# A change to a kernel

A Trainium2 kernel in raw Bass. Each change is traced through the code before it is run; then its result is given, and at the end why.

## The inputs

From the reference program:

~~~python
D_MODEL = 1024
BATCH = 1
SEQ = 256
DEPTH = 2
CHUNK = 64
Q_BLOCK = 128
MLA_HEADS = 8
MLA_NOPE = 64
MLA_ROPE = 32
MLA_V = 64
MLA_Q_RANK = 256
MLA_KV_RANK = 128
ROPE_THETA = 10000.0
CONV_GROUPS = 4
CONV_GROUP_WIDTH = 64
CONV_CH = CONV_GROUPS * CONV_GROUP_WIDTH
CONV_WIDTH = 3
SB_HEADS = 4
SB_HEAD_DIM = 64
SB_WIDTH = SB_HEADS * SB_HEAD_DIM
D_MIX = MLA_HEADS * MLA_V + CONV_CH + SB_WIDTH
IN_SIZES = (MLA_Q_RANK, MLA_KV_RANK, MLA_ROPE,
            CONV_CH, CONV_CH, CONV_CH,
            SB_WIDTH, SB_WIDTH, SB_WIDTH)
IN_COLS = sum(IN_SIZES)
IN_SPLITS = tuple(int(v) for v in np.cumsum(IN_SIZES)[:-1])
PEER_HEADS = 8
PEER_N_KEYS = 128
PEER_N_EXPERTS = PEER_N_KEYS * PEER_N_KEYS
PEER_D_KEY = 256
PEER_HALF = PEER_D_KEY // 2
PEER_TOPK = 16
PEER_TOKEN_BLOCK = 128
LN_EPS = 1e-5
RMS_EPS = 1e-6
DEEPNORM_ALPHA = (2.0 * DEPTH) ** 0.25
DEEPNORM_BETA = (8.0 * DEPTH) ** -0.25
NEG_INF = -1e30
GRID_W = 64
CTX_LEN = 256
HEAD_DIM = 64
N_Q_HEADS = 8
def setup_inputs(seed=0):
    out = dict(first_inputs(seed))
    for name, value in second_inputs(seed + 1).items():
        if name != "x":
            out[name + "_2"] = value
    return out
def setup_inputs(seed=0):
    import zlib
    import numpy as np
    out = dict(_drawn_inputs(seed))
    spreads = {}
    factors = {'q_norm_g': 8.0,
     'kv_norm_g': 8.0,
     'norm_pre_mix_2': 2.801,
     'norm_post_mix_2': 2.749,
     'norm_post_ffn_2': 2.94,
     'sink_2': 64.0}
    for name, (base, spread) in spreads.items():
        noise = np.random.default_rng([zlib.crc32(name.encode()), seed]).standard_normal(out[name].shape)
        drawn = base * np.exp(spread * noise) if base else spread * noise
        out[name] = __import__('jax').numpy.asarray(drawn.astype(out[name].dtype))
    for name, factor in factors.items():
        out[name] = (out[name] * factor).astype(out[name].dtype)
    return out
~~~

## The kernel

This version passes the check below. Parts that the changes do not touch are left out, as marked.

~~~python
import math
from contextlib import ExitStack
import numpy as np
import concourse.bass as bass
from concourse import mybir
P = 128
D = 1024
DC = D // P
S = 256
NT = S // P
LAYERS = 2
ALPHA = (2.0 * LAYERS) ** 0.25
# ... lines 13 to 16 left out
RH = ROPE // 2
# ... lines 18 to 21 left out
KEYS, TOPK, PH = 128, 16, 8
SETS = 2 * PH
PICKS = PH * TOPK
# ... lines 25 to 29 left out
NF = FF // P
MODC = 32
CONST = {}
# ... lines 33 to 39 stand in the diff
def constants():
    c = np.zeros((P, NCONST), np.float32)
    def put(name, a):
        lo, hi = CONST[name]
        c[:, lo:hi] = np.asarray(a, np.float32).reshape(P, hi - lo)
    i = np.arange(P)
    put("ident", np.eye(P))
    put("ones", np.ones((P, P)))
    put("later", (i[:, None] > i[None, :]))
    put("sbmask", (i[:, None] < i[None, :]))
    m = np.zeros((P, 2 * P))
    m[:P // 2, P + P // 2:] = -1e30
    put("chunkmask", m)
    q = np.arange(S)
    w = np.where(np.abs(q[:, None] - q[None, :]) <= 128, 0.0, -1e30)
    put("window", w.reshape(NT, P, S).transpose(1, 0, 2))
    a = 2 * np.pi * np.outer(q, q) / S
    cs = np.concatenate([np.cos(a), np.sin(a)], 1) / math.sqrt(S * 64)
    put("dft", cs.reshape(NT, P, 2 * S).transpose(1, 0, 2))
    j = np.arange(64)
    b = 2 * np.pi * np.outer(j, j) / 64
    cc = np.zeros((2, P, P))
    for h in range(2):
        cc[0, h * 64:h * 64 + 64, h * 64:h * 64 + 64] = np.cos(b)
        cc[1, h * 64:h * 64 + 64, h * 64:h * 64 + 64] = -np.sin(b)
    put("dftc", cc.transpose(1, 0, 2))
    f = np.float32(10000.0) ** (-np.arange(16, dtype=np.float32) / 16)
    ang = np.concatenate([(q // 64).astype(np.float32)[:, None] * f, (q % 64).astype(np.float32)[:, None] * f], 1)
    for name, fn in (("cos2", np.cos), ("sin2", np.sin)):
        put(name, fn(ang.astype(np.float64)).reshape(NT, P, 32).transpose(1, 0, 2))
# ... lines 70 to 75 stand in the diff
    ALU, ACT, AX = mybir.AluOpType, mybir.ActivationFunctionType, mybir.AxisListType
    ctx = ExitStack()
    with ctx:
        ctx.enter_context(nc.allow_non_contiguous_dma(reason="small vectors and column blocks of weights"))
        def sb(name, shape, dt=f32):
            return ctx.enter_context(nc.sbuf_tensor(name, shape, dt))
# ... lines 82 to 87 left out
        X = sb("X", [P, NT, D])
        XC = sb("XC", [P, NT, D])
        XN = sb("XN", [P, NT, D])
        HT = sb("HT", [P, DC, S])
        HN = sb("HN", [P, NT, D])
        W = sb("W", [P, NW, WC])
        RING = sb("RING", [P, NR, D])
# ... lines 95 to 104 stand in the diff
        VC0 = sb("VC0", [P, NT, P])
        KC1 = XC[:, 0, :].rearrange("p (v s) -> p v s", v=4)
        VC1 = XC[:, 1, 0:NT * P].rearrange("p (t s) -> p t s", t=NT)
        COS = sb("COS", [P, NT, RH])
        SIN = sb("SIN", [P, NT, RH])
# ... lines 110 to 123 left out
        PS8 = sb("PS8", [P, PH])
        ACTS = sb("ACTS", [P, PICKS])
        IDX = sb("IDX", [P, NG], u32)
# ... lines 127 to 133 stand in the diff
            return K_[:, lo:hi]
# ... lines 135 to 140 stand in the diff
        K1 = carve(1536, 1536).rearrange("p (t h n) -> p t h n", t=NT, h=H1)
        S1 = carve(0, 3072)
        V1 = carve(3072, 1024).rearrange("p (t h n) -> p t h n", t=NT, h=H1)
# ... lines 144 to 161 left out
        SS = [carve(at, 2048).rearrange("p (u n) -> p u n", u=SETS) for at in (4096, 0)]
        TM = carve(6144, 1024)
        CD = carve(8192, GHEADS * 256)
        EQ = carve(10240, GP * TOPK)
        SKN = carve(12288, 2048).rearrange("p (h e n) -> p h e n", h=PH, e=2)
        SKT = XN[:, :, :].rearrange("p t n -> p (t n)").rearrange("p (u n) -> p u n", u=SETS)
        TV = carve(12288, GSETS * TOPK).rearrange("p (u k) -> p u k", u=GSETS)
        TI = carve(12416, GSETS * TOPK).bitcast(u32).rearrange("p (u k) -> p u k", u=GSETS)
        TIF = carve(12544, GSETS * TOPK).rearrange("p (u k) -> p u k", u=GSETS)
# ... lines 171 to 175 left out
        SLOT = [RING[:, s, :] for s in range(NR)] + [carve(16384 - (NG - s) * D, D) for s in range(NR, NG)]
# ... lines 177 to 185 left out
        for who, nb in (("l", 4), ("c", 2)):
            at = 8704
            S2_[who] = carve(at, H2 * nb * P).rearrange("p (h n) -> p h n", h=H2)
            at += H2 * nb * P
            PT2_[who] = carve(at, 4 * nb * P).rearrange("p (r b n) -> p r b n", r=4, b=nb)
            at += 4 * nb * P
            SG_[who] = carve(at, 512).rearrange("p (r n) -> p r n", r=2)
            WB_[who] = carve(at + 512, 512).rearrange("p (c n) -> p c n", c=4)
        GU = carve(0, NF * S).rearrange("p (f s) -> p f s", f=NF)
        RB = 7
        BK = [ctx.enter_context(nc.psum_tensor(f"bank{i}", [P, 512], f32)) for i in range(RB)]
        OB = ctx.enter_context(nc.psum_tensor("obank", [P, 512], f32))
        filled = sem("filled")
# ... lines 199 to 211 left out
        def mark(kind, p):
            if (kind, p) not in marks:
                marks[kind, p] = sem(f"{kind}_{p}")
            return marks[kind, p]
        banks, order = {}, []
        by_count = {"V": 0, "A": 0}
        def wait_full(eng, name):
            n = banks[name][0]
            eng.wait_ge(filled, n + 1)
            return BK[n % RB]
        def wait_empty(eng, *names):
            for name in names:
                _, by, count = banks[name]
                eng.wait_ge(emptied[by], count)
        stream = []
        passes_b = ["b0", "b1"]
        score_order = [("pq", 0), ("pq", 1), ("pq", 2), ("ps", (0, 0)), ("pq", 3), ("ps", (0, 1)),
                       ("pq", 4), ("pq", 5), ("pq", 6), ("ps", (0, 2)), ("pq", 7), ("ps", (0, 3))] + \
# ... lines 230 to 235 stand in the diff
            for before, q in zip(groups, groups[1:]):
                events += [("mr", q), ("mc", before)]
            return events + [("mc", groups[-1])]
        block = ctx.enter_context(nc.Block())
        @block.tensor
        def _(pe):
            passed = [0]
            chunks = []
            def open_bank(name, by):
                n = len(order)
                if n >= RB:
                    wait_empty(pe, order[n - RB])
                by_count[by] += 1
                banks[name] = (n, by, by_count[by])
                order.append(name)
                return BK[n % RB]
            def weight(src):
                n = len(chunks)
                k, cols = src.shape[1], src.shape[2]
                view = W[:, n % NW, 0:k * cols].rearrange("p (k c) -> p k c", k=k)
                e = {"src": src, "dst": view, "n": n, "free": None}
                chunks.append(e)
                stream.append(e)
                pe.wait_ge(w_landed[n % NW], 16 * (n // NW + 1))
                return view
            def last_read(mm, closing):
                if closing:
                    mm.then_inc(filled, 1)
                    chunks[-1]["free"] = (filled, closing)
                else:
                    passed[0] += 1
                    mm.then_inc(w_passed, 1)
                    chunks[-1]["free"] = (w_passed, passed[0])
# ... lines 269 to 275 left out
            def transposes(name, by, parts, rows=P):
                b = open_bank(name, by)
                for j, a in enumerate(parts):
                    mm = pe.transpose(b[0:rows, j * P:(j + 1) * P], a, ident)
                mm.then_inc(filled, 1)
            def cols_of(w_, c0, n, k=DC):
                return w_.rearrange("(k p) n -> p k n", p=P)[:, :, c0:c0 + n]
            def by_tokens(name, by, w, cols, hT, closing=True):
                b = open_bank(name, by)
# ... lines 285 to 289 left out
                last_read(mm, banks[name][0] + 1)
            def by_columns(name, by, w, hT):
                b = open_bank(name, by)
                for j in range(2):
                    for k in range(DC):
                        mm = pe.matmul(b[:, j * S:(j + 1) * S], w[:, k, j * P:(j + 1) * P], hT[:, k, :],
                                       start=(k == 0), stop=(k == DC - 1))
                last_read(mm, banks[name][0] + 1)
            def pace(beside, k):
                k = int(k)
                if beside is not None:
                    pe.wait_ge(slots_free, 2 * (1 + beside * NT * 2 * (PICKS // NG) + k))
# ... lines 302 to 351 stand in the diff
                    transposes(("hT", p, i, c2), by[c2 % 2],
                               [XN[:, t, (2 * c2 + j) * P:(2 * c2 + j + 1) * P] for j in range(2) for t in range(NT)])
            def wait_hT(p, i):
                wait_empty(pe, *[("hT", p, i, c2) for c2 in range(4)])
            def block1(l):
                p = f"b{l}"
                if l == 1:
                    pace(0, NT * 2 * (PICKS // NG))
# ... lines 360 to 362 left out
                def wch(c0, n):
                    return weight(win[:, :, c0:c0 + n])
# ... lines 365 to 368 left out
                for name, c0, by in (("cb", 416, "A"), ("cc", 672, "A"), ("ch", 928, "V"), ("sq", 1184, "A"), ("sk", 1440, "A")):
                    by_columns((name, p), by, wch(c0, 256), HT)
# ... lines 371 to 375 left out
                for i, (kt, qt) in enumerate(((0, 0), (1, 1), (0, 1))):
                    b = open_bank(("z", p, i), "A")
# ... lines 378 to 380 left out
                    mm.then_inc(filled, 1)
                w = weight(d["w_uq"][l].rearrange("(k p) n -> p k n", p=P))
                wait_empty(pe, ("lt", p, 0), ("lt", p, 1))
                for t in range(NT):
                    for j, (c0, n) in enumerate(((0, 5 * QK), (5 * QK, 3 * QK))):
                        b = open_bank(("uq", p, t, j), "A")
                        for k in range(2):
                            mm = pe.matmul(b[:, 0:n], LTT[:, k, t * P:(t + 1) * P], w[:, k, c0:c0 + n],
                                           start=(k == 0), stop=(k == 1))
                        if t == NT - 1 and j == 1:
                            last_read(mm, banks["uq", p, t, j][0] + 1)
                        else:
                            mm.then_inc(filled, 1)
                w = weight(d["w_ukv"][l].rearrange("(k p) n -> p k n", p=P))
                for t in range(NT):
                    for j in range(2):
                        b = open_bank(("ukv", p, t, j), "V")
                        mm = pe.matmul(b[:, :], LTT[:, 2, t * P:(t + 1) * P], w[:, 0, j * 512:(j + 1) * 512],
                                       start=True, stop=True)
                        if t == NT - 1 and j == 1:
                            last_read(mm, banks["ukv", p, t, j][0] + 1)
                        else:
                            mm.then_inc(filled, 1)
                pe.wait_ge(mark("spm", p), 1)
                for i in range(3):
                    b = open_bank(("cs", p, i), "V")
                    mm = pe.matmul(b[:, :], const("later"), SP[:, i * 512:(i + 1) * 512], start=True, stop=(i < 2))
                    if i == 2:
                        mm = pe.matmul(b[:, :], const("ones"), SP[:, 512:1024], start=False, stop=True)
                    mm.then_inc(filled, 1)
# ... lines 411 to 418 left out
                for t in range(NT):
                    per = 4 // (t + 1)
                    for i in range(H1 // per):
                        b = open_bank(("s", p, t, i), "V")
# ... lines 423 to 426 left out
                        mm.then_inc(filled, 1)
                pe.wait_ge(mark("sw", p), 1)
                wait_empty(pe, ("sv", p))
                b = open_bank(("so", p), "V")
# ... lines 431 to 433 left out
                for h in range(SBH):
                    c = slice(h * SBD, (h + 1) * SBD)
                    o_ = b[:, 256 + h * SBD:256 + (h + 1) * SBD]
                    pe.matmul(o_, ES[:, 512 + h * P:512 + (h + 1) * P], SV[:, 1, c], start=True, stop=False)
# ... lines 438 to 444 stand in the diff
                    per = 4 // (t + 1)
                    for i in range(H1 // per):
# ... lines 447 to 449 left out
                for t in range(NT):
                    b = open_bank(("mo", p, t), "V")
                    for h in range(H1):
                        for kt in range(t + 1):
                            at = t * 1024 + (h * (t + 1) + kt) * P
                            mm = pe.matmul(b[:, h * VD:(h + 1) * VD], PT1[:, at:at + P], V1[:, kt, h, :],
                                           start=(kt == 0), stop=(kt == t))
                    mm.then_inc(filled, 1)
                wo = d["w_o"][l].rearrange("(k p) n -> p k n", p=P)
                pe.wait_ge(mark("co", p), 1)
                for i, (c0, c1) in enumerate(((0, 128), (256, 384), (512, 640))):
                    transposes(("cT", p, i), "VA"[i % 2],
                               [XN[:, t, c:c + P] for c in (c0, c1) for t in range(NT)])
                pe.wait_ge(mark("conv", p), 1)
                for j in range(4):
                    w = weight(wo[:, :, j * 256:(j + 1) * 256])
# ... lines 466 to 469 left out
                if l == 0:
                    ada_columns("b0", d["ada_w"][0], [0], range(4, 8))
                ada_early(l, 2)
                load([(SKN[:, :, 0, :], d["peer_k1"][l].rearrange("h n d -> n h d")),
                      (SKN[:, :, 1, :], d["peer_k2"][l].rearrange("h n d -> n h d"))],
                     mark("skn", p), (filled, len(order)))
# ... lines 476 to 485 left out
                def scores(t, i):
                    wait_empty(pe, ("pq", p, 2 * i), ("pq", p, 2 * i + 1), ("kk", p, i))
                    b = open_bank(("ps", p, t, i), "A")
# ... lines 489 to 491 left out
                    mm.then_inc(filled, 1)
                for what, n in score_order:
                    if what == "pq":
                        by_columns(("pq", p, n), "A", weight(wq[:, :, n * 256:(n + 1) * 256]), HT)
# ... lines 496 to 502 stand in the diff
                modulated(p, 0, 1, VA)
                win = d["w_in_2"][l].rearrange("(k p) n -> p k n", p=P)
                todo = ["kv"] if kv_only else ["q0", "q1", "kv", "u0", "u1"]
                at = {"q0": 0, "q1": 256, "kv": 512, "u0": 768, "u1": 1024}
                for i, name in enumerate(todo):
                    w = weight(win[:, :, at[name]:at[name] + 256])
# ... lines 509 to 512 left out
                if not kv_only:
# ... lines 514 to 517 left out
                    dft = const("dft").rearrange("p (t n) -> p t n", t=NT)
                    for c in range(4):
                        b = open_bank(("pf", p, c), "A")
# ... lines 521 to 523 left out
                        mm.then_inc(filled, 1)
# ... lines 525 to 533 left out
                for i in range(2):
                    b = open_bank(("mw", p, i), V)
                    for j in range(4):
                        c, e = 2 * i + j // 2, j % 2
                        mm = pe.matmul(b[:, j * P:(j + 1) * P], const("dftc")[:, e * P:(e + 1) * P], WB[:, c, :],
                                       start=True, stop=True)
                    mm.then_inc(filled, 1)
                wait_empty(pe, *[(n, p, i) for n in ("qT", "kT") for i in range(2)])
                nb = 4 if who == "l" else 2
                for t in range(NT):
                    for h in range(H2):
                        v = 2 * (h // 4) + h % 2
                        b = open_bank(("s", p, t, h), V)
# ... lines 547 to 550 left out
                        mm.then_inc(filled, 1)
                    if t == 0:
                        wait_empty(pe, *[("pf", p, c) for c in range(4)], ("mw", p, 0), ("mw", p, 1))
                        for i in range(2):
                            b = open_bank(("fo", p, i), "A")
# ... lines 556 to 560 left out
                            mm.then_inc(filled, 1)
# ... lines 562 to 585 left out
                for j in range(4):
                    w = weight(wo[:, :, j * 256:(j + 1) * 256])
# ... lines 588 to 593 left out
                for c in range(NF // 2):
                    bs = []
                    for g, src in enumerate((wg, wu)):
                        w = weight(src[:, :, c * 256:(c + 1) * 256])
                        if c == 0 and g == 0:
                            wait_hT(p, 2)
                        for j in range(2):
                            if g == 0:
                                bs.append(open_bank(("gu", p, 2 * c + j), "V"))
                            for k in range(DC):
                                mm = pe.matmul(bs[j][:, g * S:(g + 1) * S], w[:, k, j * P:(j + 1) * P], HT[:, k, :],
                                               start=(k == 0 and g == 0), stop=(k == DC - 1 and g == 1),
                                               skip_group_check=True)
                            if g == 1 and j == 0:
                                mm.then_inc(filled, 1)
                        last_read(mm, g == 1 and banks["gu", p, 2 * c + 1][0] + 1)
                wd = d["w_down_2"][l].rearrange("(c k p) n -> c p k n", p=P, k=2)
                bs = [open_bank(("dn", p, t, hf), V) for t in range(NT) for hf in range(2)]
                wait_empty(pe, ("gu", p, NF - 1))
                for c in range(NF // 2):
                    w = weight(wd[c])
                    for t in range(NT):
                        for hf in range(2):
                            for k in range(2):
                                mm = pe.matmul(bs[2 * t + hf][:, :], GU[:, 2 * c + k, t * P:(t + 1) * P],
                                               w[:, k, hf * 512:(hf + 1) * 512],
                                               start=(c == 0 and k == 0), stop=(c == NF // 2 - 1 and k == 1))
                            if c == NF // 2 - 1 and (t, hf) != (1, 1):
                                mm.then_inc(filled, 1)
                    last_read(mm, c == NF // 2 - 1 and banks["dn", p, 1, 1][0] + 1)
# ... lines 624 to 626 left out
            pe.wait_ge(mark("cact", "all"), 1)
            ada_columns("b0", d["ada_w"][0], [0], range(4))
            pe.wait_ge(vectors, 16 * 17)
            transposes(("col", 0), "A", [CIN[:, s, :] for s in range(4)])
# ... lines 631 to 644 stand in the diff
            load_rows(d["ln2_g"][1], d["ln2_b"][1])
            block2("l0", 0, "l")
            block2("l1", 1, "l")
        @block.sync
        def _(sp):
            sp.dma_start(K_[:, :], d["consts"]).then_inc(consts_in, 16)
            sp.wait_ge(mark("cleared", "all"), 1)
            for r, c in enumerate((d["c"][0], d["c_2"][0], d["c_ctx_2"])):
                sp.dma_start(CIN[8 * r:8 * r + 8, 4, :], c.rearrange("(r c) -> r c", c=P)).then_inc(conditions, 16)
            chunks = [e for e in stream if "dst" in e]
            for e in stream:
# ... lines 656 to 658 left out
                if "dst" in e:
# ... lines 660 to 662 left out
                    sp.dma_start(e["dst"], e["src"]).then_inc(w_landed[n % NW], 16)
                else:
                    if e["after"]:
                        sp.wait_ge(*e["after"])
                    for dst, src in e["pairs"]:
                        sp.dma_start(dst, src).then_inc(e["landed"], 16)
# ... lines 669 to 672 left out
        def _(gp):
            gp.memset(FENCE[:, :], 0.0)
            gp.wait_ge(mark("cleared", "all"), 1)
            for s, (a, pq, pk, cw) in enumerate((("ada_b", "q_norm_g", "kv_norm_g", "conv_w"),) * 2):
# ... lines 677 to 686 left out
            for l in range(LAYERS):
                p = f"b{l}"
                for t in range(NT):
                    for table, first, many in ((0, 0, GP), (0, GP, GP), (1, 0, PICKS)):
# ... lines 691 to 694 left out
                        with gp.Fori(0, many // NG) as i:
                            for hf in range(2):
# ... lines 697 to 699 left out
                                               EX[:, t, bass.ds(i * NG + (first + hf * GH), GH)]).then_inc(staged, 1)
                                gp.wait_ge(staged, n + 1)
                                gp.tensor_tensor(FENCE[:, :], FENCE[:, :], FENCE[:, :], ALU.add)
# ... lines 703 to 709 stand in the diff
            def do(ins, s=chain):
                n[s.name] = n.get(s.name, 0) + 1
                ins.then_inc(s, 1)
                last[0] = (s, n[s.name])
            def settle():
                eng.wait_ge(*last[0])
            def looped(s, times):
                n[s.name] = n.get(s.name, 0) + times
# ... lines 718 to 723 left out
        def _(act):
            do, settle, _, n = stepper(act, a_step)
            A = act.activation
            def free(name, ins):
                do(ins, emptied["A"])
                assert n[emptied["A"].name] == banks[name][2] and banks[name][1] == "A", name
            def copy(name, out_, src=None, scale=1.0):
                b = wait_full(act, name)
                free(name, A(out_, b[:, :] if src is None else src(b), ACT.Copy, scale=scale))
# ... lines 733 to 735 left out
            def modulate(p, i, chunks=(1, 3)):
                m, sh = MODS[p], (0 if i == 0 else 16)
                for c2 in chunks:
                    b = wait_full(act, ("hT", p, i, c2))
                    for j in range(2):
                        c = 2 * c2 + j
# ... lines 742 to 769 stand in the diff
                copy(("kl", p), QL[:, :, 256:LAT], lambda b: two(b[:, :])[:, :, 0:160])
                copy(("cb", p), CB, lambda b: two(b[:, :]))
# ... lines 772 to 787 left out
                do(A(ES, ES, ACT.Ln, bias=const("one")), mark("L", p))
                for t in range(NT):
                    for j, (c0, w) in enumerate(((0, 5 * QK), (5 * QK, 3 * QK))):
                        copy(("uq", p, t, j), Q1[:, t, c0:c0 + w], lambda b: b[:, 0:w])
# ... lines 792 to 796 left out
                for t in range(NT):
                    act.wait_ge(mark("smax", p), t + 1)
                    w = (t + 1) * P
                    for h in range(H1):
# ... lines 801 to 815 stand in the diff
                    root(p, i)
                for event in events[3:]:
                    ada_event(*event)
# ... lines 819 to 825 left out
                for what, n_ in score_order:
                    if what == "pq":
                        copy(("pq", p, n_), PQ[:, 2 * n_:2 * n_ + 2, :], lambda b: two(b[:, :]))
                        continue
                    t, i = n_
# ... lines 831 to 838 stand in the diff
                    do(A(GW[:, t, :], GW[:, t, :], ACT.Exp), mark("te", p))
                    act.wait_ge(mark("dots", p), t + 1)
                    do(A(ACTS[:, :], ACTS[:, :], ACT.Gelu), mark("gelu", p))
                alongside(NT)
                root(p, 5)
            def block2(p, l, who, kv_only=False):
# ... lines 845 to 847 left out
                halves = (0, 1) if both else (1,)
# ... lines 849 to 860 left out
                for i in halves:
# ... lines 862 to 864 left out
                for i in halves:
# ... lines 866 to 885 left out
                for i in halves:
# ... lines 887 to 894 left out
                for f in range(NF):
# ... lines 896 to 898 left out
                    do(A(SG[:, f % 2, :], b[:, 0:S], ACT.Silu), mark("sg", p))
# ... lines 900 to 902 left out
                        for hf in range(2):
                            copy(("dn", p, t, hf), XN[:, t, hf * 512:(hf + 1) * 512])
# ... lines 905 to 928 stand in the diff
            do(A(SIN[:, :, :], ANG[:, 0, :, :], ACT.Sin), mark("tables", "all"))
            block1(0, next_layer)
# ... lines 931 to 935 left out
        def _(ve):
            do, settle, looped, n = stepper(ve, v_step)
            def free(name, ins):
                do(ins, emptied["V"])
                assert n[emptied["V"].name] == banks[name][2] and banks[name][1] == "V", name
            def copy(name, out_, src=None):
                b = wait_full(ve, name)
                free(name, ve.tensor_copy(out_, b[:, :] if src is None else src(b)))
# ... lines 944 to 947 left out
            def stats(p, i, src, eps, rms, parts=None):
                if parts is None:
                    parts = ST6
                    for t in range(NT):
                        for hf in range(2):
                            do(ve.bn_stats(ST6[:, t, hf, :], src[:, t, hf * 512:(hf + 1) * 512]))
# ... lines 954 to 967 left out
            def normalise(p, i, src, eps, rms, dst, done):
                stats(p, i, src, eps, rms)
                for t in range(NT):
                    if rms:
                        ins = ve.tensor_scalar(dst[:, t, :], src[:, t, :], RSD[:, t, 0:1], None, ALU.mult)
                    else:
                        ins = ve.tensor_scalar(dst[:, t, :], src[:, t, :], MV[:, t, 0:1], RSD[:, t, 0:1],
# ... lines 975 to 986 left out
            def finish_mod(p, src_pass, col, half, norm, who):
                m, r, h = MODS[p], (0, 24)[half], half * 16
                wait_empty(ve, *[("mc", src_pass, q) for q in range(4 * half, 4 * half + 4)])
                do(ve.tensor_tensor(MC[:, m, h:h + 8], CR[:, who, h:h + 8], COLV[:, col, r:r + 8], ALU.add))
                c = slice(h + 8, h + 16)
                do(ve.scalar_tensor_tensor(out=MC[:, m, c], in0=CR[:, who, c], scalar=1.0, in1=COLV[:, col, r + 8:r + 16],
                                           op0=ALU.add, op1=ALU.add), v_step if norm else mark("mod", p))
                settle()
                if norm:
                    do(ve.tensor_tensor(MC[:, m, c], MC[:, m, c], COLV[:, col, 48 + 8 * half:56 + 8 * half], ALU.mult),
                       mark("mod", p))
                    settle()
            def over_tiles(row, width=D):
                return row.rearrange("p (o n) -> p o n", o=1).to_broadcast([P, NT, width])
# ... lines 1001 to 1010 left out
            def angles():
                ve.wait_ge(consts_in, 16)
                ve.wait_ge(vectors, 16 * 17)
                a, b, k, pf = ANG[:, 0, :, :], ANG[:, 1, :, :], ANG[:, 2, :, :], ANG[:, 3, :, 0]
                do(ve.tensor_copy(pf, POS[:, :]))
                settle()
                do(ve.tensor_tensor(a, ANG[:, 3, :, 0:1].to_broadcast([P, NT, RH]),
                                    const("invf").rearrange("p (o n) -> p o n", o=1).to_broadcast([P, NT, RH]), ALU.mult))
# ... lines 1019 to 1024 left out
                c1 = 6.28125
                c2 = float(np.float32(round((2 * math.pi - c1) * 2 ** 21) / 2 ** 21))
                for c in (c1, c2, 2 * math.pi - c1 - c2):
# ... lines 1028 to 1037 left out
                do(ve.tensor_scalar(b, b, edge, -edge, ALU.min, ALU.max), mark("angles", "all"))
            def route(p, l, t, g):
                wait_empty(ve, *[("ps", p, t, i) for i in ((0, 1), (2, 3))[g]])
                picks = slice(g * GP, (g + 1) * GP)
                def top16(vals, sets, tmp, top, at):
# ... lines 1043 to 1046 left out
                    for u in range(sets):
                        do(ve.match_replace(tmp3[:, u, :], top[:, u, 0:8], vals[:, u, :], -3.0e38))
                        do(ve.max_index(at[:, u, 0:8], top[:, u, 0:8], vals[:, u, :]))
# ... lines 1050 to 1054 left out
                    for u in range(sets):
                        do(ve.max_index(at[:, u, 8:16], top[:, u, 8:16], tmp3[:, u, :]))
# ... lines 1057 to 1060 left out
                full = [P, GHEADS, TOPK, TOPK]
                do(ve.tensor_tensor(CD.rearrange("p (h i j) -> p h i j", h=GHEADS, i=TOPK),
                                    tv[:, :, 0, :].unsqueeze(3).to_broadcast(full),
                                    tv[:, :, 1, :].unsqueeze(2).to_broadcast(full), ALU.add))
# ... lines 1065 to 1069 left out
                do(ve.tensor_scalar(BQ[:, 1, :], bp, TOPK - 1, None, ALU.bitwise_and))
                settle()
                do(ve.tensor_copy(BF, BQ))
                do(ve.tensor_tensor(GW[:, t, picks].rearrange("p (h k) -> p h k", h=GHEADS), BV,
                                    BV[:, :, 0:1].to_broadcast([P, GHEADS, TOPK]), ALU.subtract),
# ... lines 1075 to 1191 left out
            def block1(l, alongside):
# ... lines 1193 to 1200 left out
                def finish_gate(half, bias, s):
                    wait_empty(ve, *[("ga", p, 0, half, hf) for hf in range(2)])
# ... lines 1203 to 1272 left out
                if l == 0:
                    ve.wait_ge(mark("tables", "all"), 1)
# ... lines 1275 to 1345 left out
                def finish(t):
# ... lines 1347 to 1349 left out
                    do(ve.tensor_tensor(HN[:, t, :], HN[:, t, :], GA[:, gs[1], :], ALU.mult))
# ... lines 1351 to 1369 left out
            def block2(p, l, who, kv_only=False):
# ... lines 1371 to 1373 left out
                if who == "c":
                    for q in ("c", "l"):
                        for half in range(2):
                            finish_mod(f"{q}{l}", p, 2 + l, half, True, 2 if q == "c" else 1)
                    gates = [GATES[p, 1]] + ([GATES[p, 2]] if l == 0 else [])
                    wait_empty(ve, *[("ga", p, w, half, hf) for w in ([1, 2] if l == 0 else [1])
                                     for half in range(2) for hf in range(2)])
                    for op in (ALU.add, ALU.mult):
                        rows_here()
                        for i, gs in enumerate(gates):
                            for half in range(2):
                                do(ve.tensor_tensor(GA[:, gs[half], :], GA[:, gs[half], :], ROWS[:, half, :], op),
                                   rows_read if i == len(gates) - 1 and half else v_step)
                        settle()
                        yield
                gs = GATES[("c0", 2) if p == "c0" else ("c0", 1) if p == "l0" else ("c1", 1)]
# ... lines 1390 to 1398 left out
                if who == "l":
                    x = QKV[:, :, 0:640].rearrange("p t (h i e) -> p t h i e", h=10, e=2)
                    full = [P, NT, 10, 32]
                    cs = [const(c).rearrange("p (t n) -> p t n", t=NT).unsqueeze(2).to_broadcast(full) for c in ("cos2", "sin2")]
# ... lines 1403 to 1421 left out
                win = const("window").rearrange("p (t n) -> p t n", t=NT)
                for t in range(NT):
# ... lines 1424 to 1450 left out
                    do(ve.tensor_tensor(XN[:, t, 0:512].rearrange("p (h n) -> p h n", h=H2),
                                        OB[:, :].rearrange("p (h n) -> p h n", h=H2),
                                        RS8[:, t, :].unsqueeze(2).to_broadcast([P, H2, HD]), ALU.mult), mark("oe", p))
# ... lines 1454 to 1463 left out
                def residual(i, g, parts=None, names=None):
# ... lines 1465 to 1467 left out
                    for t in range(NT):
                        for hf in range(2) if names else (0,):
                            c = slice(hf * 512, (hf + 1) * 512) if names else slice(0, D)
                            src = BK[banks[names[2 * t + hf]][0] % RB][:, :] if names else XN[:, t, :]
                            ins = ve.scalar_tensor_tensor(out=XN[:, t, c], in0=src, scalar=RSD[:, t, 0:1], in1=GA[:, g, c],
# ... lines 1473 to 1489 left out
                if who == "l":
                    for k, name in enumerate(names):
                        do(ve.bn_stats(ST6[:, k // 2, k % 2, :], wait_full(ve, name)[:, :]))
                    residual(4, gs[1], ST6, names)
                else:
# ... lines 1495 to 1500 stand in the diff
            angles()
            def undivided(stage, rounds):
                if rounds:
                    rounds((0, ROUNDS))
            c0, c1 = block2("c0", 0, "c"), block2("c1", 1, "c", kv_only=True)
            CONTEXT = {1: {0: [c0], 3: [c0], 6: [c0], 8: [c0], 9: [c0], 11: [c0], 14: [c0]},
                       2: {k: [c0] for k in range(1, NF // 2 + 1)},
                       3: {2: [c0], 9: [c1, c1, c1], 11: [c1], 13: [c1]}}
            def context(stage, rounds):
                if stage == 0:
                    next(c0)
                    next(c0)
# ... lines 1513 to 1521 left out
                if stage == 3:
                    for c in (c0, c1):
# ... lines 1524 to 1530 left out
INPUTS = ["x", "c", "positions", "ada_w", "ada_b", "w_in", "q_norm_g", "kv_norm_g", "w_uq", "w_ukv", "conv_w", "w_o",
          "ln1_g", "ln1_b", "peer_wq", "peer_k1", "peer_k2", "peer_u", "peer_v", "ln2_g", "ln2_b", "c_2", "ctx_2",
          "c_ctx_2", "w_ada_2", "b_ada_2", "norm_pre_mix_2", "norm_post_mix_2", "norm_pre_ffn_2", "norm_post_ffn_2",
          "w_in_2", "w_out_2", "w_fourier_2", "sink_2", "w_gate_2", "w_up_2", "w_down_2"]
def kernel(**inputs):
# ... lines 1536 to 1539 left out
    for name in INPUTS:
        arrays[f"in_{name}"] = np.ascontiguousarray(inputs[name])
    arrays["in_consts"] = constants()
    for key, a in arrays.items():
        d[key[3:]] = nc.dram_tensor(key, a.shape, mybir.dt.from_np(a.dtype), kind="ExternalInput").ap()
    out = nc.dram_tensor("out_x", (1, S, D), mybir.dt.float32, kind="ExternalOutput").ap()
# ... lines 1546 to 1548 left out
~~~

## The check

Each version is built for the chip and then run in the instruction-level simulator with its race detector on. The run must end, and the outputs must be finite and agree with the reference within bounds. A version can fail by a data race, a semaphore race, a deadlock, NaN or inf, wrong values, a read of memory that it has not written, or a refusal by the build. The simulator fills memory that was never written with NaN and refuses most reads of bytes that still belong to an earlier tile. The race detector takes semaphore waits and drains, with what follows from them, as order. Queue order serves between TensorE's matmuls and transposes, except in the row-tile case below; on another engine it does not order a compute instruction's write after an earlier compute instruction's read, whatever the distance. It also counts as data races, when nothing orders them, two engines on one PSUM bank and 32-partition quadrant, reads included; two matmuls from different row tiles of one tiling mode into one bank and quadrant; and two Pool instructions in which different Q7 cores both read or both write the same 16 partitions, the cores being counted from each operand's start partition. A wait on an engine's compute instruction covers its earlier compute instructions. Most reads of SBUF or PSUM bytes last written under another tensor's name are refused, padding included.

## Change 1, to the kernel above

~~~diff
--- before.py
+++ after.py
@@ -33,7 +33,7 @@
 _at = 0
 for _name, _n in (("ident", P), ("ones", P), ("later", P), ("sbmask", P), ("chunkmask", 2 * P),
                   ("window", NT * S), ("dft", NT * 2 * S), ("dftc", 2 * P), ("cos2", NT * 32),
-                  ("sin2", NT * 32), ("invf", RH), ("iota", TOPK), ("one", 1)):
+                  ("sin2", NT * 32), ("who", 3), ("invf", RH), ("iota", TOPK), ("one", 1)):
     CONST[_name] = (_at, _at + _n)
     _at += _n
 NCONST = _at
@@ -70,6 +70,7 @@
     put("invf", np.tile(np.float32(10000.0) ** (-np.arange(RH, dtype=np.float32) / RH), (P, 1)))
     put("iota", np.tile(np.arange(TOPK), (P, 1)))
     put("one", np.ones((P, 1)))
+    put("who", i[:, None] % 32 == np.arange(3)[None, :])
     return c
 def network(nc, d, out):
     f32, u32, i32, bf16 = mybir.dt.float32, mybir.dt.uint32, mybir.dt.int32, mybir.dt.bfloat16
@@ -95,10 +96,10 @@
         ACC = sb("ACC", [P, D])
         JUNK = ACC[:, :].bitcast(bf16).rearrange("p (e n) -> p e n", e=2)
         GA = sb("GA", [P, 5, D])
-        ROWT = GA[:, 3, :].rearrange("p (q n) -> p q n", q=2)
+        ROWT = sb("ROWT", [P, 2, 512])
         ROWS = sb("ROWS", [P, 2, D])
         COLV = sb("COLV", [P, 5, P])
-        CACT = sb("CACT", [P, 3 * DC])
+        CACT = sb("CACT", [P, DC, 32])
         CR = sb("CR", [P, 3, MODC])
         MC = sb("MC", [P, 4, MODC])
         KC0 = sb("KC0", [P, 4, S])
@@ -127,7 +128,6 @@
         COL = sb("COL", [P, 2 * NG])
         FENCE = sb("FENCE", [1, 8])
         POS = sb("POS", [P, NT], i32)
-        ANG = sb("ANG", [P, 4, NT, RH])
         WK = sb("WORK", [P, 16384])
         def const(name):
             lo, hi = CONST[name]
@@ -135,6 +135,7 @@
         ident = const("ident")
         def carve(at, n):
             return WK[:, at:at + n]
+        ANG = carve(13312, 4 * NT * RH).rearrange("p (v t n) -> p v t n", v=4, t=NT)
         CIN = carve(0, 5 * P).rearrange("p (s c) -> p s c", s=5)
         o = 0
         Q1 = carve(0, 1536).rearrange("p (t n) -> p t n", t=NT)
@@ -230,6 +231,10 @@
                       [("ps", (1, i)) for i in range(4)]
         EARLY = ((0, 1), (2,), (3, 4))
         LATE = (5, 6, 7)
+        GATES = {("b0", 0): (0, 1), ("b1", 0): (0, 2), ("c0", 1): (0, 1), ("c0", 2): (3, 4), ("c1", 1): (3, 4)}
+        GATE_GROUPS = ((8, 9), (10, 11))
+        def group_column(q):
+            return (q // 4) * 3 * D + (q % 4) * 512 if q < 8 else (2 * D, 5 * D)[(q - 8) // 2] + (q % 2) * 512
         def columns_order(groups):
             groups = list(groups)
             events = [("mr", groups[0])]
@@ -302,50 +307,39 @@
             def ada_columns(p, aw, whos, groups, beside=None):
                 nw = len(whos)
                 src = aw.rearrange("(k p) n -> p k n", p=P)
+                groups = list(groups)
                 for kind, q in columns_order(groups):
+                    half = groups.index(q) % 2
                     if kind == "mr":
-                        at = (0, 3 * D)[q // 4] + (q % 4) * 512
+                        at = group_column(q)
                         pace(beside, 1.25 * groups.index(q))
                         b = open_bank(("mr", p, q), "A")
                         for c in range(2):
                             w = weight(src[:, :, at + c * 256:at + (c + 1) * 256])
                             for k in range(DC):
-                                mm = pe.matmul(b[0:nw, c * 256:(c + 1) * 256],
-                                               CACT[:, whos[0] * DC + k:whos[-1] * DC + k + 1:DC], w[:, k, :],
-                                               start=(k == 0 and c == 0), stop=(k == DC - 1 and c == 1),
+                                r = 32 * (k % 4)
+                                mm = pe.matmul(b[r:r + 32, c * 256:(c + 1) * 256], CACT[:, k, :], w[:, k, :],
+                                               start=(k < 4 and c == 0), stop=(k >= 4 and c == 1),
                                                skip_group_check=True)
                             last_read(mm, c == 1 and banks["mr", p, q][0] + 1)
-                    else:
-                        wait_empty(pe, ("mr", p, q))
+                        continue
+                    wait_empty(pe, ("mr", p, q))
+                    if q < 8:
                         b = open_bank(("mc", p, q), "A")
                         for j in range(4):
-                            mm = pe.transpose(b[:, j * nw:(j + 1) * nw], ROWT[0:nw, q % 2, j * P:(j + 1) * P],
-                                              ident[0:nw, 0:nw])
+                            mm = pe.matmul(b[:, j * nw:(j + 1) * nw], ROWT[:, half, j * P:(j + 1) * P],
+                                           const("who")[:, whos[0]:whos[-1] + 1], start=True, stop=True)
                         mm.then_inc(filled, 1)
-            def ada_gates(p, aw, gates, halves, beside=None):
-                src = aw.rearrange("(k p) n -> p k n", p=P)
-                for half in halves:
-                    at = (2 * D, 5 * D)[half]
-                    for hf in range(2):
-                        pace(beside, 10 + 1.25 * (2 * half + hf))
-                        bs = [open_bank(("ga", p, who, half, hf), "A") for who in gates]
-                        for c in range(2):
-                            w = weight(src[:, :, at + hf * 512 + c * 256:at + hf * 512 + (c + 1) * 256])
-                            for i, who in enumerate(gates):
-                                for k in range(DC):
-                                    mm = pe.matmul(bs[i][:, c * 256:(c + 1) * 256],
-                                                   CACT[:, who * DC + k:who * DC + k + 1].to_broadcast([P, P]), w[:, k, :],
-                                                   start=(k == 0 and c == 0), stop=(k == DC - 1 and c == 1),
-                                                   skip_group_check=True)
-                                if c == 1 and who != gates[-1]:
-                                    mm.then_inc(filled, 1)
-                            last_read(mm, c == 1 and banks["ga", p, gates[-1], half, hf][0] + 1)
+                        continue
+                    for who in (u for u in whos if (p, u) in GATES):
+                        b = open_bank(("ga", p, who, (q - 8) // 2, q % 2), "A")
+                        pe.matmul(b[:, :], const("who")[:, who:who + 1].to_broadcast([P, P]), ROWT[:, half, :],
+                                  start=True, stop=True).then_inc(filled, 1)
             def ada_early(l, place):
                 if l == 1:
                     ada_columns("c0", d["w_ada_2"][0], [1, 2], EARLY[place])
-            def ada(p, aw, whos, gates, beside=None, groups=range(8)):
-                ada_columns(p, aw, whos, groups, beside)
-                ada_gates(p, aw, gates, range(2), beside)
+            def ada(p, aw, whos, beside=None, groups=range(8)):
+                ada_columns(p, aw, whos, [*groups, *GATE_GROUPS[0], *GATE_GROUPS[1]], beside)
             def modulated(p, i, ny, by="VA"):
                 pe.wait_ge(mark("y", p), ny)
                 for c2 in range(4):
@@ -438,7 +432,7 @@
                     mm = pe.matmul(o_, ES[:, 1024 + h * P:1024 + (h + 1) * P], SV[:, 0, c], start=False, stop=True)
                 mm.then_inc(filled, 1)
                 if l == 0:
-                    ada_gates("b0", d["ada_w"][0], [0], [0])
+                    ada_columns("b0", d["ada_w"][0], [0], GATE_GROUPS[0])
                 ada_early(l, 1)
                 for t in range(NT):
                     pe.wait_ge(mark("ex", p), t + 1)
@@ -496,7 +490,7 @@
                     else:
                         scores(*n)
                 if l == 0:
-                    ada_gates("b0", d["ada_w"][0], [0], [1])
+                    ada_columns("b0", d["ada_w"][0], [0], GATE_GROUPS[1])
             def block2(p, l, who, kv_only=False):
                 S2, PT2, WB = S2_[who], PT2_[who], WB_[who]
                 V, VA = ("V", "VA") if who == "l" else ("A", "AA")
@@ -631,14 +625,14 @@
             load_rows(d["ada_b"][0][2 * D:3 * D], d["ada_b"][0][5 * D:6 * D])
             block1(0)
             load_rows(d["ln2_g"][0], d["ln2_b"][0])
-            ada("b1", d["ada_w"][1], [0], [0], beside=0)
+            ada("b1", d["ada_w"][1], [0], beside=0)
             load_rows(d["ada_b"][1][2 * D:3 * D], d["ada_b"][1][5 * D:6 * D])
             block1(1)
-            ada("c0", d["w_ada_2"][0], [1, 2], [1, 2], beside=1, groups=LATE)
+            ada("c0", d["w_ada_2"][0], [1, 2], beside=1, groups=LATE)
             load_rows(d["b_ada_2"][0][2 * D:3 * D], d["b_ada_2"][0][5 * D:6 * D])
             load_rows(d["norm_post_mix_2"][0], d["norm_post_ffn_2"][0])
             block2("c0", 0, "c")
-            ada("c1", d["w_ada_2"][1], [1, 2], [1])
+            ada("c1", d["w_ada_2"][1], [1, 2])
             load_rows(d["b_ada_2"][1][2 * D:3 * D], d["b_ada_2"][1][5 * D:6 * D])
             load_rows(d["norm_post_mix_2"][1], d["norm_post_ffn_2"][1])
             block2("c1", 1, "c", kv_only=True)
@@ -703,7 +697,6 @@
                                 for s in range(hf * GH, (hf + 1) * GH):
                                     gp.indirect_dma_start(SLOT[s], None, rows, bass.IndirectOffsetOnAxis(IDX[:, s:s + 1], 0))\
                                       .then_inc(rows_in[s], 16)
-        GATES = {("b0", 0): (0, 1), ("b1", 0): (0, 2), ("c0", 1): (0, 1), ("c0", 2): (3, 4), ("c1", 1): (3, 4)}
         MODS = {"b0": 0, "b1": 0, "c0": 1, "c1": 1, "l0": 2, "l1": 3}
         def stepper(eng, chain):
             n, last = {}, [None]
@@ -742,28 +735,30 @@
                         ins = A(HT[:, c, :], b[:, j * S:(j + 1) * S], ACT.Identity,
                                 bias=MC[:, m, sh + c:sh + c + 1], scale=MC[:, m, sh + 8 + c:sh + 9 + c])
                         free(("hT", p, i, c2), ins) if j else do(ins)
-            def ada_event(p, nw, kind, q):
+            def ada_event(p, whos, kind, q, half):
+                nw = len(whos)
                 if kind == "mr":
-                    copy(("mr", p, q), ROWT[0:nw, q % 2, :], lambda b: b[0:nw, :])
+                    copy(("mr", p, q), ROWT[:, half, :])
+                elif q < 8:
+                    copy(("mc", p, q), CR[:, nw - 1:2 * nw - 1, 4 * q:4 * q + 4], lambda b: b[:, 0:4 * nw].rearrange("p (u n) -> p n u", n=nw))
                 else:
-                    copy(("mc", p, q), CR[:, nw - 1:2 * nw - 1, 4 * q:4 * q + 4], lambda b: b[:, 0:4 * nw].rearrange("p (u n) -> p n u", n=nw))
-            def ada_gates(p, gates, halves):
-                for half in halves:
-                    for hf in range(2):
-                        for who in gates:
-                            copy(("ga", p, who, half, hf), GA[:, GATES[p, who][half], hf * 512:(hf + 1) * 512])
-            def ada(p, whos, gates, groups=range(8)):
-                for kind, q in columns_order(groups):
-                    ada_event(p, len(whos), kind, q)
-                ada_gates(p, gates, range(2))
+                    for who in (u for u in whos if (p, u) in GATES):
+                        at = GATES[p, who][(q - 8) // 2]
+                        copy(("ga", p, who, (q - 8) // 2, q % 2), GA[:, at, (q % 2) * 512:(q % 2 + 1) * 512])
+            def ada_events(p, whos, groups):
+                groups = list(groups)
+                return [(p, whos, kind, q, groups.index(q) % 2) for kind, q in columns_order(groups)]
+            def ada(p, whos, groups=range(8)):
+                for event in ada_events(p, whos, [*groups, *GATE_GROUPS[0], *GATE_GROUPS[1]]):
+                    ada_event(*event)
             def block1(l, alongside):
                 p = f"b{l}"
-                early = [columns_order(g) if l == 1 else [] for g in EARLY]
+                early = [ada_events("c0", [1, 2], g) if l == 1 else [] for g in EARLY]
                 for event in early[0][:1]:
-                    ada_event("c0", 2, *event)
+                    ada_event(*event)
                 root(p, 1)
                 for event in early[0][1:]:
-                    ada_event("c0", 2, *event)
+                    ada_event(*event)
                 act.wait_ge(mark("mod", p), 1)
                 modulate(p, 0)
                 copy(("ql", p), QL[:, :, 0:256], lambda b: two(b[:, :]))
@@ -801,15 +796,13 @@
                         s_ = S1[:, t * 1024 + h * w:t * 1024 + (h + 1) * w]
                         ins = A(s_, s_, ACT.Exp, bias=MX8[:, t, h:h + 1], accum_out=SUM8[:, t, h:h + 1])
                         do(ins, mark("ex", p)) if h == H1 - 1 else do(ins)
-                if l == 0:
-                    ada_gates("b0", [0], [0])
-                for event in early[1]:
-                    ada_event("c0", 2, *event)
+                for event in ada_events("b0", [0], GATE_GROUPS[0]) if l == 0 else early[1]:
+                    ada_event(*event)
                 for t in range(NT):
                     for i in range(1, 2 * (t + 1), 2):
                         copy(("pT", p, t, i), PT1[:, t * 1024 + i * 512:t * 1024 + (i + 1) * 512])
                 copy(("cT", p, 1), HT[:, 2:4, :], lambda b: two(b[:, :]))
-                events = [("b0", 1, *e) for e in columns_order(range(4, 8))] if l == 0 else [("c0", 2, *e) for e in early[2]]
+                events = ada_events("b0", [0], range(4, 8)) if l == 0 else early[2]
                 for i, first, last in ((3, 0, 1), (4, 1, 3)):
                     for event in events[first:last]:
                         ada_event(*event)
@@ -831,8 +824,8 @@
                     if t and i == 0:
                         wait_full(act, ("ps", p, 1, 3))
                     copy(("ps", p, t, i), SS[t][:, 4 * i:4 * i + 4, :], lambda b: b[:, :].rearrange("p (u n) -> p u n", u=4))
-                if l == 0:
-                    ada_gates("b0", [0], [1])
+                for event in ada_events("b0", [0], GATE_GROUPS[1]) if l == 0 else ():
+                    ada_event(*event)
                 for t in range(NT):
                     alongside(t)
                     act.wait_ge(mark("tx", p), t + 1)
@@ -905,24 +898,26 @@
                 root(p, 4)
             def next_layer(stage):
                 if stage == 0:
-                    ada("b1", [0], [0])
+                    ada("b1", [0])
             def context(stage):
                 if stage == 0:
-                    ada("c0", [1, 2], [1, 2], LATE)
+                    ada("c0", [1, 2], LATE)
                 elif stage == 1:
                     next(c0)
                 else:
                     next(c0, None)
                     act.wait_ge(mark("xu", "c0"), 2)
-                    ada("c1", [1, 2], [1])
+                    ada("c1", [1, 2])
                     for _ in block2("c1", 1, "c", kv_only=True):
                         pass
             c0 = block2("c0", 0, "c")
             copy(("col", 1), COLV[:, 4, :], lambda b: b[:, 0:P])
             settle()
-            do(A(CACT[:, :], COLV[:, 4, 0:3 * DC], ACT.Silu), mark("cact", "all"))
-            for kind, q in columns_order(range(4)):
-                ada_event("b0", 1, kind, q)
+            act.wait_ge(mark("cleared", "all"), 1)
+            do(A(CACT[:, :, 0:3].rearrange("p k r -> p r k"), COLV[:, 4, 0:3 * DC].rearrange("p (r k) -> p r k", r=3), ACT.Silu),
+               mark("cact", "all"))
+            for event in ada_events("b0", [0], range(4)):
+                ada_event(*event)
             copy(("col", 0), COLV[:, 0:4, :], lambda b: b[:, :].rearrange("p (s c) -> p s c", s=4))
             act.wait_ge(mark("angles", "all"), 1)
             do(A(COS[:, :, :], ANG[:, 1, :, :], ACT.Sin))
@@ -1495,6 +1490,7 @@
                     wait_empty(ve, *names)
                     residual(4, gs[1])
                 yield
+            do(ve.memset(CACT[:, :, :], 0.0))
             do(ve.memset(CIN, 0.0), mark("cleared", "all"))
             ve.sem_inc(slots_free, 2)
             n[slots_free.name] = 2
~~~

### Trace

1. The diff, in order:
   - Constants: `who` (3 columns) is added.
   - `ROWT` leaves `GA[:, 3, :]` and becomes its own [P,2,512].
   - `CACT` grows from [P,24] to [P,8,32].
   - `ANG` moves into WORK at columns 13312–13439 (4·2·16 = 128).
   - `GATES` moves up; `GATE_GROUPS` and `group_column` are new.
   - PE `ada_columns`: four column tiles per bank, a `who` matmul in place of the transposes, and gates as groups 8–11. `ada_gates` is removed.
   - ACT: `ada_event`, `ada_events` and `ada` follow the new order. CACT is written with a stride after waiting on `cleared`.
   - VE: a memset of CACT is added.

2. Constants. `put("who", i[:, None] % 32 == np.arange(3)[None, :])` gives [128,3], which reshapes to (P,3). `%` binds before `==`, so column w is 1 at partitions w, w+32, w+64 and w+96. NCONST rises by 3, and `const` looks names up. K_ is one DMA, and PE has used `ident` from it before any `who` read.

3. Column tiles. `r = 32 * (k % 4)`; out is `b[r:r + 32, c*256:(c+1)*256]`, with stationary CACT[:, k, :] of 128×32. Trips k=0..3 write quadrants 0..3, and k=4..7 return to them. Could the four `start` flags in one bank clear each other? The Trainium skill's PSUM page says `first_mm` clears the bank only on the quadrants the matmul writes, so each quadrant is cleared by its own first matmul at c=0. At c=0, k=4 adds to k=0. At c=1, k=0..3 have no start and meet clear bits on columns 256–511, so they overwrite; k=4..7 add. All 128×512 words are written. All eight matmuls use all 128 rows, so no two row tiles meet, and a start at 0/32/64/96 is a legal column tile per the TensorE page.

4. Counting. At c=0 `last_read` increments `w_passed`; at c=1, `filled`. It is attached to k=7 only. PE matmuls complete in program order, so it covers the other tiles. Two weight chunks per group, as the old gate code had per `hf`.

5. CACT: who writes the bytes first? `do(ve.memset(CACT[:, :, :], 0.0))` precedes the CIN memset that raises `cleared`; a wait on that covers the earlier memset. ACT waits for `cleared`, writes columns 0:3 and raises `cact`; PE waits `cact` ≥ 1. Columns 3..31 are zero, so partitions r+3..r+31 of the sums are zero and not NaN. The view `"p k r -> p r k"` is [P,3,8] with steps 1 and 32; the source is COLV[:,4,8r+k], so the value lands at [k,r]. Shapes agree, and `settle()` still follows the COLV copy.

6. Reduction. For q<8 the output [128,nw] is ROWT block j transposed times `who` columns whos[0]..whos[-1]: the four partial rows of that condition are summed. Column j·nw+n matches `"p (u n) -> p n u"`. Each j has `start=True`, but nothing accumulates across j and the data is kept. For gates, a step-0 stationary [P,P] puts the same sum on every partition; the removed code used a broadcast stationary of the same form. Group 8 reads 2D, 9 reads 2D+512, 10 reads 5D, 11 reads 5D+512. ACT writes GATES[...][(q-8)//2] at (q%2)·512: consistent.

7. ROWT reuse. Order: mr g0 (slot 0), mr g1 (slot 1), mc g0, mr g2 (slot 0), and so on. Does ACT overwrite slot 0 under mc g0? Its copy waits `filled` for mr g2, which PE issued after mc g0, so the wait covers that read. The last groups of b1, 10 and 11, take slots 0 and 1 by the same rule. For LATE, `[5,6,7,8,...]` gives 8 index 3, slot 1, on both engines. A new call begins with mr after the old mc on PE, so the same wait holds there. Before mc, `wait_empty(pe, ("mr", p, q))` covers ACT's write.

8. Bank order and deadlock. PE now stalls on ACT inside b0's gates: mr8, mr9, ga8, ga9. ACT runs these right after the Exp loop, which needs `smax`, whose `s` banks are already issued. Layer 1 has the same stall at the same place through `ada_early(l, 1)` and `early[1]`. Opening ga9 waits on the bank seven earlier: among s10..s13, so, mr8, mr9, ga8, ga9 that is s11, emptied by VE before `smax` completes. Closed by what ACT already required.

9. Second b0 site: after the score loop PE issues mr10, mr11, ga10, ga11, and ACT takes them after all ps copies, before `alongside`. The ps copies need only PE's already issued score banks, ps(1,3) included. Per-engine counts keep the same sequence on both sides, for c1 too: u=2 is skipped by the `(p, u) in GATES` filter on both.

10. Pace. b1 gates: 1.25·8..11 gives 10, 11, 12, 13, as before. For c0 they fall from 10..13 to 3, 5, 6, 7. Can ACT then overwrite GA too early? c0 writes rows 0, 1, 3, 4. b1 reads row 0 before its second HT, which PE needed for the `pq` banks; b0's row 1 was read before b1 began. b1's later read is row 2, in `finish`. The chain VE mark → PE → `filled` → ACT orders the printed reads. Lower paces cannot add a wait. For c1, `act.wait_ge(mark("xu", "c0"), 2)` still precedes, and the old alias wrote row 3 there anyway.

11. ANG. SKN covers 12288–14335, and gather slots may too. ACT's Sin calls precede its block1, including its HT chunks 1 and 3; PE's projections need those emptied. So users fed by projections, the SKN load after `filled`, and gathers come after Sin. CIN is 0–639. The layer-0 carves and VE lines left out are not visible; no printed early writer touches 13312. The tensor name is WORK throughout.

12. Space. ROWT +4096, CACT +928, ANG −512, constants +12: 4524 bytes per partition. NW and several tensors are left out, so the total cannot be formed.

13. Weighing: no fault follows from the printed lines. The riskiest accesses are the four-quadrant accumulation in one bank, closed by per-quadrant clearing with `start=(k < 4 and c == 0)`, and ANG inside WORK, closed by the HT dependence on ACT. Residual risk lies in the space total and unseen carves. The forecast is that the version passes.

Verdict before the run: it passes the check (chance of passing: 80 in 100).

### Result

The version passed the check. It also gave the right result on a Trainium2 chip.

## Why change 1 passed

A near version was refused by the build:

~~~text
AssertionError: ('mr', 'c1', 10)
  line 754, in ada: ada_event(*event)
  line 741, in ada_event: copy(("mr", p, q), ROWT[:, half, :])
  line 725, in copy: free(name, A(out_, b[:, :] if src is None else src(b), ACT.Copy, scale=scale))
  line 722, in free: assert n[emptied["A"].name] == banks[name][2] and banks[name][1] == "A", name
~~~

From that version to this one:

~~~diff
--- before.py
+++ after.py
@@ -232,4 +232,5 @@
         EARLY = ((0, 1), (2,), (3, 4))
         LATE = (5, 6, 7)
+        GATES = {("b0", 0): (0, 1), ("b1", 0): (0, 2), ("c0", 1): (0, 1), ("c0", 2): (3, 4), ("c1", 1): (3, 4)}
         GATE_GROUPS = ((8, 9), (10, 11))
         def group_column(q):
@@ -331,5 +332,5 @@
                         mm.then_inc(filled, 1)
                         continue
-                    for who in whos:
+                    for who in (u for u in whos if (p, u) in GATES):
                         b = open_bank(("ga", p, who, (q - 8) // 2, q % 2), "A")
                         pe.matmul(b[:, :], const("who")[:, who:who + 1].to_broadcast([P, P]), ROWT[:, half, :],
@@ -697,5 +698,4 @@
                                     gp.indirect_dma_start(SLOT[s], None, rows, bass.IndirectOffsetOnAxis(IDX[:, s:s + 1], 0))\
                                       .then_inc(rows_in[s], 16)
-        GATES = {("b0", 0): (0, 1), ("b1", 0): (0, 2), ("c0", 1): (0, 1), ("c0", 2): (3, 4), ("c1", 1): (3, 4)}
         MODS = {"b0": 0, "b1": 0, "c0": 1, "c1": 1, "l0": 2, "l1": 3}
         def stepper(eng, chain):
@@ -743,8 +743,7 @@
                     copy(("mc", p, q), CR[:, nw - 1:2 * nw - 1, 4 * q:4 * q + 4], lambda b: b[:, 0:4 * nw].rearrange("p (u n) -> p n u", n=nw))
                 else:
-                    for who in whos:
-                        at = GATES.get((p, who))
-                        if at:
-                            copy(("ga", p, who, (q - 8) // 2, q % 2), GA[:, at[(q - 8) // 2], (q % 2) * 512:(q % 2 + 1) * 512])
+                    for who in (u for u in whos if (p, u) in GATES):
+                        at = GATES[p, who][(q - 8) // 2]
+                        copy(("ga", p, who, (q - 8) // 2, q % 2), GA[:, at, (q % 2) * 512:(q % 2 + 1) * 512])
             def ada_events(p, whos, groups):
                 groups = list(groups)
~~~

The easiest place to break was the agreement between PE and ACT over which banks `emptied["A"]` counts. `open_bank` gives each "A" bank the next number, and ACT's `free` asserts that its own count equals `banks[name][2]`. That rule comes from the code.

For `c1`, `whos` is `[1, 2]`, but `GATES` has `("c1", 1)` and no `("c1", 2)`. The near version's PE looped `for who in whos` and opened a bank for both, while ACT's `GATES.get((p, who))` skipped condition 2. By `columns_order` the events run mr 9, group 8's gates, mr 10. PE numbered two gate banks for group 8 and ACT freed one, so at mr 10 ACT stood one short. That is the message, `AssertionError: ('mr', 'c1', 10)`.

Here both engines use `for who in (u for u in whos if (p, u) in GATES)`, with `GATES` defined ahead of the PE block, so each of groups 8 to 11 has one gate bank for `c1`. What the mismatch would do without the assertion is not run.

The other risk, four column tiles in one bank, holds by `start=(k < 4 and c == 0)`: the Trainium skill's PSUM page limits a `first_mm` clear to the bank on the quadrants written.

The trace in hindsight. Step 9 decided it: it compared the per-engine counts and named the `(p, u) in GATES` filter on both sides as what skips condition 2 of `c1`, the very line the near version lacked. Recounted, 4096 + 928 − 512 + 12 = 4524 bytes, the paces 3, 5, 6, 7, and s11 seven banks before ga9 all hold.

The result settles step 12's open space total and, for the orders run, step 11's unseen carves. Step 2's claim that `ident` was used before `who`, step 8's VE emptying of s11 and step 10's reads of `GA` rows rested partly on left-out lines. The chip's right result agrees with step 3 on the four quadrants.

To carry over. When a change lets two engines generate the same sequence of counted banks from a list, check that both apply the same filter for every pass, above all one such as `c1` where the list is longer than the table of destinations.
